# A change to a kernel

A Trainium2 kernel in Tile for eight cores. Each change is traced through the code before it is run; then its result is given, and at the end why.

## The inputs

From the reference program:

~~~python
D_MODEL = 1024
BATCH = 1
SEQ = 256
DEPTH = 1
CHUNK = 64
N_ATTN_HEADS = 8
HEAD_DIM = 64
D_ATTN = N_ATTN_HEADS * HEAD_DIM
LEFT_CHUNKS = 8
BAND = (LEFT_CHUNKS + 1) * CHUNK
REL_MAX = 128
REL_MIN = -(CHUNK - 1)
N_REL = REL_MAX - REL_MIN + 1
D_CONV = D_MODEL - D_ATTN
CONV_WIDTH = 31
D_MIX = D_ATTN + D_CONV
D_IN_COLS = 3 * D_ATTN + 2 * D_CONV
N_EXPERTS = 32
TOP_K = 4
D_EXPERT = D_MODEL
SWIGLU_ALPHA = 1.702
SWIGLU_LIMIT = 7.0
RMS_EPS = 1e-5
LN_EPS = 1e-5
kernel_name = "hymba_conformer_chunkattn_moe_block"
_drawn_inputs = setup_float32
def setup_float32(seed: int = 0) -> dict:
    key = jax.random.key(0)
    ks = jax.random.split(key, 20)
    f32 = jnp.float32
    L = DEPTH
    def nrm(k, shape, scale):
        return scale * jax.random.normal(k, shape, f32)
    return {
        "x": nrm(ks[0], (BATCH, SEQ, D_MODEL), 1.0),
        "norm_mix_g": 1.0 + nrm(ks[1], (L, D_MODEL), 0.02),
        "w_in": nrm(ks[2], (L, D_MODEL, D_IN_COLS), D_MODEL ** -0.5),
        "conv_dw_w": nrm(ks[3], (L, CONV_WIDTH, D_CONV), CONV_WIDTH ** -0.5),
        "conv_dw_b": nrm(ks[4], (L, D_CONV), 0.02),
        "conv_ln_g": 1.0 + nrm(ks[5], (L, D_CONV), 0.02),
        "conv_ln_b": nrm(ks[6], (L, D_CONV), 0.02),
        "rel_bias": nrm(ks[7], (L, N_ATTN_HEADS, N_REL), 0.1),
        "w_out": nrm(ks[8], (L, D_MIX, D_MODEL), D_MIX ** -0.5),
        "norm_ffn_g": 1.0 + nrm(ks[9], (L, D_MODEL), 0.02),
        "router_w": nrm(ks[10], (L, D_MODEL, N_EXPERTS), D_MODEL ** -0.5),
        "router_b": nrm(ks[11], (L, N_EXPERTS), 0.01),
        "exp_w_gate": nrm(ks[12], (L, N_EXPERTS, D_MODEL, D_EXPERT), D_MODEL ** -0.5),
        "exp_b_gate": nrm(ks[13], (L, N_EXPERTS, D_EXPERT), 0.02),
        "exp_w_up": nrm(ks[14], (L, N_EXPERTS, D_MODEL, D_EXPERT), D_MODEL ** -0.5),
        "exp_b_up": nrm(ks[15], (L, N_EXPERTS, D_EXPERT), 0.02),
        "exp_w_down": nrm(ks[16], (L, N_EXPERTS, D_EXPERT, D_MODEL), D_EXPERT ** -0.5),
        "exp_b_down": nrm(ks[17], (L, N_EXPERTS, D_MODEL), 0.02),
        "norm_final_g": 1.0 + nrm(ks[18], (D_MODEL,), 0.02),
    }
def setup_float32(seed=0):
    import zlib
    import numpy as np
    out = dict(_drawn_inputs(seed))
    spreads = {}
    factors = {'exp_b_gate': 6.565, 'exp_b_up': 8.0, 'exp_b_down': 6.317, 'norm_final_g': 2.904}
    for name, (base, spread) in spreads.items():
        noise = np.random.default_rng([zlib.crc32(name.encode()), seed]).standard_normal(out[name].shape)
        drawn = base * np.exp(spread * noise) if base else spread * noise
        out[name] = __import__('jax').numpy.asarray(drawn.astype(out[name].dtype))
    for name, factor in factors.items():
        out[name] = (out[name] * factor).astype(out[name].dtype)
    return out
def setup_inputs():
    return {k: jnp.asarray(v).astype(jnp.bfloat16) for k, v in setup_float32(0).items()}
~~~

## The kernel

This version passes the check below.

~~~python
import concourse.bass as bass
import concourse.tile as tile
from concourse import mybir
ACT = mybir.ActivationFunctionType
OP = mybir.AluOpType
AX = mybir.AxisListType
BF = mybir.dt.bfloat16
F32 = mybir.dt.float32
F16 = mybir.dt.float16
GROUPS = [list(range(8))]
ALL = ("core_a", "core_b", "hbm")
CAP = 64
NE = 4
LIM = 7.0
def input_shard_spec():
    return {
        "conv_dw_w": (None, None, ALL),
        "conv_dw_b": (None, ALL),
        "conv_ln_g": (None, ALL),
        "conv_ln_b": (None, ALL),
        "rel_bias": (None, ALL, None),
        "exp_w_gate": (None, ALL, None, None),
        "exp_b_gate": (None, ALL, None),
        "exp_w_up": (None, ALL, None, None),
        "exp_b_up": (None, ALL, None),
        "exp_w_down": (None, ALL, None, None),
        "exp_b_down": (None, ALL, None),
    }
def kernel(tc: tile.TileContext, ins: dict, outs: list) -> None:
    nc = tc.nc
    out = outs[0]
    pe, dve, act, pool, sp = nc.tensor, nc.vector, nc.scalar, nc.gpsimd, nc.sync
    from contextlib import ExitStack
    with ExitStack() as stack:
        cst = stack.enter_context(tc.sbuf_pool(name="cst", bufs=1))
        wrk = stack.enter_context(tc.sbuf_pool(name="wrk", bufs=1))
        c4 = stack.enter_context(tc.sbuf_pool(name="c4", bufs=5))
        wp = stack.enter_context(tc.sbuf_pool(name="wp", bufs=8))
        ps = stack.enter_context(tc.psum_pool(name="ps", bufs=1))
        dr = stack.enter_context(tc.tile_pool(name="dr", bufs=1, space=bass.MemoryType.DRAM))
        def bank(k, dt=F32, name=None):
            return ps.tile([128, 512 if dt == F32 else 1024], dt, tag=f"b{k}", name=name or f"bank{k}")
        def big(name, dt=BF):
            return c4.tile([128, 2112], dt, tag="c4", name=name)
        seq = tc.keep_in_program_order
        neghalf = cst.tile([128, 2], F32, name="neghalf")
        dve.memset(neghalf[:], -0.5)
        warm = cst.tile([128, 1], F32, name="warm")
        act.activation(out=warm[:], in_=neghalf[:, 0:1], func=ACT.Tanh)
        xt_ = big("xt")
        xt = xt_[:, 0:2048].rearrange("p (t f) -> p t f", t=2)
        for t in range(2):
            sp.dma_start(out=xt[:, t, :], in_=ins["x"][0, t * 128:(t + 1) * 128, :])
        onesb = cst.tile([128, 128], BF, name="onesb")
        dve.memset(onesb[:], 1.0)
        pid = nc.partition_id()
        w_in = ins["w_in"][0].rearrange("(k p) (b c) -> p k b c", p=128, b=5)
        wi = wrk.tile([128, 8, 5, 64], BF, tag="p5", name="wi")
        for b, eng in ((3, sp), (4, act), (0, sp), (1, act), (2, sp)):
            eng.dma_start(out=wi[:, :, b, :], in_=w_in[:, :, b, bass.ds(pid * 64, 64)])
        wo = wrk.tile([128, 1024], BF, tag="p2d", name="wo")
        gm = wrk.tile([8, 128], BF, name="gm")
        cw = wrk.tile([32, 2, 64], BF, name="cw")
        Ed = dr.tile([1, 512], BF, name="Ed")
        Bm = wrk.tile([128, 256], BF, name="Bm")
        rb_ = ins["rel_bias"][0, 0:1, :]
        def toeplitz(src, off, rows, cols):
            return bass.AP(src.tensor, src.offset + off, [[1, rows], [1, cols]])
        row = wrk.tile([1, 2432], BF, name="row")
        R_FG, R_NG, R_LG, R_LB, R_RB, R_CB = 0, 1024, 2048, 2112, 2176, 2208
        ident = cst.tile([128, 128], BF, name="ident")
        identh = cst.tile([128, 128], F16, name="identh")
        identf = cst.tile([128, 128], F32, name="identf")
        pool.affine_select(out=identh[:], in_=onesb[:], compare_op=OP.is_equal, fill=0.0, base=0, pattern=[[-1, 128]], channel_multiplier=1)
        eps = cst.tile([128, 1], F32, name="eps")
        dve.memset(eps[:], 1e-5)
        dve.memset(cw[:], 0.0)
        pool.dma_start(out=gm[:], in_=ins["norm_mix_g"][0:1, :].rearrange("o (k p) -> (o k) p", p=128))
        pool.dma_start(out=cw[0:31, 0, :], in_=ins["conv_dw_w"][0])
        pool.dma_start(out=cw[1:32, 1, :], in_=ins["conv_dw_w"][0])
        dve.tensor_copy(out=ident[:], in_=identh[:])
        dve.tensor_copy(out=identf[:], in_=identh[:])
        bg = wrk.tile([128, 128], BF, name="bg")
        bu = wrk.tile([128, 128], BF, name="bu")
        dve.memset(bg[:], 0.0)
        dve.memset(bu[:], 0.0)
        flip = cst.tile([128, 128], BF, name="flip")
        pool.affine_select(out=flip[:], in_=onesb[:], compare_op=OP.is_equal, fill=0.0, base=-127, pattern=[[1, 128]], channel_multiplier=1)
        bdn = wrk.tile([NE, 1024], BF, tag="p2e", name="bdn")
        hc = wrk.tile([128, 288], F16, name="hc")
        dve.memset(hc[:, 0:32], 0.0)
        def late_loads():
            yield lambda: sp.dma_start(out=Ed[0:1, 64:256], in_=ins["rel_bias"][0, 0:1, :])
            yield lambda: sp.dma_start(out=Ed[0:1, 0:64], in_=ins["rel_bias"][0, 0:1, 0:64])
            yield lambda: sp.dma_start(out=Ed[0:1, 256:384].unsqueeze(2), in_=ins["rel_bias"][0, 0:1, 191:192].unsqueeze(1).to_broadcast([1, 128, 1]))
            yield lambda: sp.dma_start(out=wo[0:64, :], in_=ins["w_out"][0, bass.ds(pid * 64, 64), :])
            yield lambda: sp.dma_start(out=row[0:1, R_CB:R_CB + 64], in_=ins["conv_dw_b"][0:1, :])
            yield lambda: sp.dma_start(out=Bm[:], in_=toeplitz(Ed[0:1, 0:384], 0, 128, 256))
            yield lambda: sp.dma_start(out=row[0:1, R_LG:R_LG + 64], in_=ins["conv_ln_g"][0:1, :])
            yield lambda: sp.dma_start(out=row[0:1, R_LB:R_LB + 64], in_=ins["conv_ln_b"][0:1, :])
            yield lambda: sp.dma_start(out=wo[64:128, :], in_=ins["w_out"][0, bass.ds(pid * 64 + 512, 64), :])
            yield lambda: sp.dma_start(out=bdn[:], in_=ins["exp_b_down"][0])
            yield lambda: sp.dma_start(out=bg[0:32, :], in_=ins["exp_b_gate"][0].rearrange("e (f p) -> (e f) p", p=128))
            yield lambda: sp.dma_start(out=bu[0:32, :], in_=ins["exp_b_up"][0].rearrange("e (f p) -> (e f) p", p=128))
        W = {}
        stream = []
        late = late_loads()
        def load_w(kind, e):
            t = wp.tile([128, 8, 1024], BF, tag="w", name=f"w_{kind}{e}")
            src = ins[{"g": "exp_w_gate", "u": "exp_w_up", "d": "exp_w_down"}[kind]][0, e]
            src = src.rearrange("(k p) f -> p k f", p=128)
            early = kind != "d" and e == 0
            if (kind, e) == ("d", 3):
                cuts = [(slice(0, 8), slice(i * 256, (i + 1) * 256)) for i in range(3)]
                cuts += [(slice(a, b), slice(768, 1024)) for a, b in ((0, 4), (4, 6), (6, 8))]
            elif early:
                cuts = [(slice(2 * i, 2 * i + 2), slice(0, 1024)) for i in range(4)]
            else:
                cuts = [(slice(i, i + 1), slice(0, 1024)) for i in range(8)]
            for ks, fs in cuts:
                d = sp.dma_start(out=t[:, ks, fs], in_=src[:, ks, fs])
                back = 3 if len(stream) < 10 else 4
                if len(stream) >= back:
                    tc.add_manual_dep(d.ins, stream[-back].ins.name, mybir.DependencyInfo(mybir.DependencyClass.Sync, mybir.DependencyReason.DATA), reason="pace the stream")
                stream.append(d)
                for _ in range(2 if early else len(stream) % 2):
                    nxt = next(late, None)
                    if nxt:
                        nxt()
            W[kind, e] = t
        ORDER = [(kind, e) for e in range(NE) for kind in "gu"] + [("d", e) for e in range(NE)]
        for kind, e in ORDER:
            load_w(kind, e)
        def heat(k, n):
            pj = bank(k, name="heat")
            for _ in range(n):
                seq(pe.matmul(pj[:, 0:512], lhsT=onesb[:], rhs=onesb[:].unsqueeze(1).to_broadcast([128, 4, 128]), start=True, stop=True))
        heat(7, 13)
        ss = wrk.tile([128, 4], F32, name="ss")
        junk = wrk.tile([128, 1024], BF, tag="p2a", name="junk")
        junk2 = wrk.tile([128, 1024], BF, tag="p2b", name="junk2")
        dve.memset(ss[:], 0.0)
        act.activation(out=junk[:], in_=xt[:, 0, :], func=ACT.Square, accum_out=ss[:, 0:1])
        dve.scalar_tensor_tensor(out=junk2[:, 0:640], in0=xt[:, 1, 0:640], scalar=1.0, in1=xt[:, 1, 0:640], op0=OP.mult, op1=OP.mult, accum_out=ss[:, 1:2])
        act.activation(out=junk[:, 0:384], in_=xt[:, 1, 640:1024], func=ACT.Square, accum_out=ss[:, 3:4])
        ms = wrk.tile([128, 2], F32, name="ms")
        dve.tensor_tensor(out=ms[:], in0=ss[:, 0:2], in1=ss[:, 2:4], op=OP.add)
        dve.tensor_scalar(out=ms[:], in0=ms[:], scalar1=1.0 / 1024, scalar2=1e-5, op0=OP.mult, op1=OP.add)
        rs = wrk.tile([128, 2], F32, name="rs")
        seq(pool.tensor_tensor(out=rs[:], in0=ms[:], in1=neghalf[:], op=OP.pow))
        xs_ = big("xs", F16)
        xs = xs_[:, 0:2048].rearrange("p (t f) -> p t f", t=2)
        for h in range(2):
            for t in range(2):
                sl = slice(h * 512, (h + 1) * 512)
                seq(dve.tensor_scalar(out=xs[:, t, sl], in0=xt[:, t, sl], scalar1=rs[:, t:t + 1], scalar2=None, op0=OP.mult))
        rwb = wrk.tile([128, 4, 64], BF, name="rwb")
        seq(pool.dma_start(out=row[0:1, R_FG:R_FG + 1024], in_=ins["norm_ffn_g"][0:1, :]))
        seq(pool.dma_start(out=row[0:1, R_NG:R_NG + 1024], in_=ins["norm_final_g"].rearrange("(o f) -> o f", o=1)))
        seq(pool.dma_start(out=row[0:1, R_RB:R_RB + 32], in_=ins["router_b"][0:1, :]))
        seq(pool.dma_start(out=rwb[:], in_=ins["router_w"][0].rearrange("(j m h) e -> m j (h e)", j=4, h=2)))
        utri = cst.tile([128, 128], BF, name="utri")
        pool.affine_select(out=utri[:], in_=onesb[:], compare_op=OP.is_gt, fill=0.0, base=0, pattern=[[1, 128]], channel_multiplier=-1)
        iotac = cst.tile([128, CAP], F32, name="iotac")
        pool.iota(iotac[:], pattern=[[1, CAP]], base=1, channel_multiplier=0, allow_small_or_imprecise_dtypes=True)
        pg = bank(6, BF)
        pe.transpose(pg[:, 0:8], gm[:], ident[0:8, 0:8])
        gT = wrk.tile([128, 8], F32, name="gT")
        act.copy(out=gT[:], in_=pg[:, 0:8])
        pw = bank(5, BF)
        pe.transpose(pw[:, 0:32], cw[:].rearrange("k s c -> k (s c)"), ident[0:32, 0:32])
        cwT = wrk.tile([128, 32], BF, name="cwT")
        act.mul(out=cwT[:], in_=pw[:, 0:32], mul=0.5)
        hT = big("hT", F16)[:, 0:2048].rearrange("p (k n) -> p k n", k=8)
        for k in range(8):
            pt = bank(k % 4, F16)
            for t in range(2):
                pe.transpose(pt[:, t * 128:(t + 1) * 128], xs[:, t, k * 128:(k + 1) * 128], identh[:])
            if k % 2 == 0:
                seq(dve.tensor_scalar(out=hT[:, k, :], in0=pt[:, 0:256], scalar1=gT[:, k:k + 1], scalar2=None, op0=OP.mult))
            else:
                act.activation(out=hT[:, k, :], in_=pt[:, 0:256], func=ACT.Copy, scale=gT[:, k:k + 1])
        id64 = wrk.tile([128, 64], BF, name="id64")
        with nc.allow_low_precision(reason="0/1 entries"):
            seq(dve.tensor_reduce(out=id64[:], in_=ident[:].rearrange("p (s c) -> p c s", s=2), axis=AX.X, op=OP.add))
        D = wrk.tile([128, 16, 64], BF, tag="p2c", name="D")
        seq(dve.tensor_tensor(out=D[:], in0=id64[:].unsqueeze(1).to_broadcast([128, 16, 64]),
                              in1=cwT[:].rearrange("p (u s) -> p u s", s=2)[:, :, 0:1].to_broadcast([128, 16, 64]), op=OP.mult))
        wif = wi[:].rearrange("p k b c -> p k (b c)")
        pag = bank(4)
        pqk = bank(5)
        for k in range(8):
            seq(pe.matmul(pag[:, 0:256], lhsT=wif[:, k, 192:320], rhs=hT[:, k, :], start=(k == 0), stop=(k == 7)))
        for k in range(8):
            seq(pe.matmul(pqk[:, 0:256], lhsT=wif[:, k, 0:128], rhs=hT[:, k, :], start=(k == 0), stop=(k == 7)))
        pv = bank(6)
        for t in range(2):
            for k in range(8):
                seq(pe.matmul(pv[:, t * 64:(t + 1) * 64], lhsT=hT[:, k, t * 128:(t + 1) * 128], rhs=wif[:, k, 128:192], start=(k == 0), stop=(k == 7)))
        pb = bank(0)
        for lo, n, src in ((0, 64, R_CB), (64, 64, R_LG), (128, 64, R_LB), (192, 32, R_RB)):
            pe.matmul(pb[:, lo:lo + n], lhsT=onesb[0:1, :], rhs=row[0:1, src:src + n], start=True, stop=True)
        th = wrk.tile([64, 256], F32, tag="k1a", name="th")
        act.activation(out=th[:], in_=pag[64:128, 0:256], func=ACT.Tanh, scale=0.5)
        dve.scalar_tensor_tensor(out=hc[0:64, 30:286], in0=th[:], scalar=1.0, in1=pag[0:64, 0:256], op0=OP.add, op1=OP.mult)
        dve.scalar_tensor_tensor(out=hc[64:128, 31:287], in0=th[:], scalar=1.0, in1=pag[0:64, 0:256], op0=OP.add, op1=OP.mult)
        qT = wrk.tile([64, 256], F16, name="qT")
        kT = wrk.tile([64, 256], F16, name="kT")
        act.mul(out=qT[:], in_=pqk[0:64, 0:256], mul=0.125)
        act.copy(out=kT[:], in_=pqk[64:128, 0:256])
        v = wrk.tile([128, 2, 64], F16, name="v")
        dve.tensor_copy(out=v[:].rearrange("p t c -> p (t c)"), in_=pv[:, 0:128])
        dve.memset(Bm[0:64, 0:64], -1.0e30)
        psc = bank(7)
        for lo, q0, k0, b0 in ((0, 0, 0, 0), (128, 128, 0, 128), (256, 128, 128, 0)):
            pe.matmul(psc[:, lo:lo + 128], lhsT=qT[:, q0:q0 + 128], rhs=kT[:, k0:k0 + 128], start=True, stop=False)
            pe.matmul(psc[:, lo:lo + 128], lhsT=Bm[:, b0:b0 + 128], rhs=flip[:], start=False, stop=True)
        sc = psc
        nmx = wrk.tile([128, 2], F32, name="nmx")
        sm = wrk.tile([128, 2], F32, name="sm")
        P = wrk.tile([128, 384], F16, name="P")
        rsm = wrk.tile([128, 2], F32, name="rsm")
        for t, (lo, hi) in enumerate(((0, 128), (128, 384))):
            dve.tensor_reduce(out=nmx[:, t:t + 1], in_=sc[:, lo:hi], axis=AX.X, op=OP.max, negate=True)
            act.activation(out=P[:, lo:hi], in_=sc[:, lo:hi], func=ACT.Exp, bias=nmx[:, t:t + 1], accum_out=sm[:, t:t + 1])
        pcv = bank(4)
        for t in range(2):
            for u in range(16):
                c0 = 2 * u + t * 128
                pe.matmul(pcv[:, t * 64:(t + 1) * 64], lhsT=hc[:, c0:c0 + 128], rhs=D[:, u, :], start=(u == 0), stop=(u == 15))
        cbb = wrk.tile([128, 224], F32, name="cbb")
        act.copy(out=cbb[:, 0:64], in_=pb[:, 0:64])
        act.mul(out=cbb[:, 64:192], in_=pb[:, 64:192], mul=0.5)
        act.copy(out=cbb[:, 192:224], in_=pb[:, 192:224])
        def bc2(ap):
            return ap.unsqueeze(1).to_broadcast([128, 2, 64])
        cv = wrk.tile([128, 2, 64], F32, name="cv")
        dve.tensor_tensor(out=cv[:], in0=pcv[:, 0:128].rearrange("p (t c) -> p t c", t=2), in1=bc2(cbb[:, 0:64]), op=OP.add)
        cs = wrk.tile([128, 4], F32, name="cs")
        cq = wrk.tile([128, 2, 64], F32, name="cq")
        dve.tensor_reduce(out=cs[:, 0:2], in_=cv[:], axis=AX.X, op=OP.add)
        dve.tensor_tensor(out=cq[:], in0=cv[:], in1=cv[:], op=OP.mult)
        dve.tensor_reduce(out=cs[:, 2:4], in_=cq[:], axis=AX.X, op=OP.add)
        pst = bank(6)
        pe.transpose(pst[0:4, 0:128], cs[:], identf[:])
        st = wrk.tile([4, 128], F32, name="st")
        dve.tensor_copy(out=st[:], in_=pst[0:4, 0:128])
        sta = wrk.tile([32, 128], F32, name="sta")
        with tc.collective(replica_groups=GROUPS, shared_outs=[sta[:]], sems=1, stream="s0") as cc:
            inc = cc.remote_dma_broadcast_einops(sta[:], st[:], remote_sem=cc.sems[0], repeat="R k f -> S (R k) f")
            cc.wait_inc(cc.sems[0], inc, acquire=[sta[:]])
        mix = wrk.tile([128, 2, 128], F16, name="mix")
        ppt = bank(0, F16)
        for i in range(3):
            pe.transpose(ppt[:, i * 128:(i + 1) * 128], P[:, i * 128:(i + 1) * 128], identh[:])
        PT = wrk.tile([128, 384], F16, name="PT")
        dve.tensor_copy(out=PT[:], in_=ppt[:, 0:384])
        dve.reciprocal(out=rsm[:], in_=sm[:])
        pav = bank(1)
        pe.matmul(pav[:, 0:64], lhsT=PT[:, 0:128], rhs=v[:, 0, :], start=True, stop=True)
        pe.matmul(pav[:, 64:128], lhsT=PT[:, 128:256], rhs=v[:, 0, :], start=True, stop=False)
        pe.matmul(pav[:, 64:128], lhsT=PT[:, 256:384], rhs=v[:, 1, :], start=False, stop=True)
        for t in range(2):
            act.activation(out=mix[:, t, 0:64], in_=pav[:, t * 64:(t + 1) * 64], func=ACT.Copy, scale=rsm[:, t:t + 1])
        s32 = wrk.tile([32, 4], F32, name="s32")
        dve.tensor_reduce(out=s32[:], in_=identf[0:32, 0:32].rearrange("p (r k) -> p k r", k=4), axis=AX.X, op=OP.add)
        dve.tensor_scalar(out=s32[:], in0=s32[:], scalar1=1.0 / 512, scalar2=None, op0=OP.mult)
        gb = wrk.tile([128, 2, 64], F32, name="gb")
        for t in range(2):
            dve.tensor_tensor(out=gb[:, t, :], in0=cv[:, t, :], in1=cbb[:, 64:128], op=OP.mult)
        pst2 = bank(6)
        pe.matmul(pst2[:, 0:4], lhsT=sta[:], rhs=s32[:], start=True, stop=True)
        nmu = wrk.tile([128, 2], F32, name="nmu")
        dve.tensor_scalar(out=nmu[:], in0=pst2[:, 0:2], scalar1=-1.0, scalar2=None, op0=OP.mult)
        var = wrk.tile([128, 2], F32, name="var")
        dve.tensor_tensor(out=var[:], in0=pst2[:, 0:2], in1=nmu[:], op=OP.mult)
        dve.tensor_tensor(out=var[:], in0=var[:], in1=pst2[:, 2:4], op=OP.add)
        dve.tensor_scalar(out=var[:], in0=var[:], scalar1=0.0, scalar2=1e-5, op0=OP.max, op1=OP.add)
        lrs = wrk.tile([128, 2], F32, name="lrs")
        seq(pool.tensor_tensor(out=lrs[:], in0=var[:], in1=neghalf[:], op=OP.pow))
        z = wrk.tile([128, 2, 64], F32, name="z")
        for t in range(2):
            dve.scalar_tensor_tensor(out=gb[:, t, :], in0=cbb[:, 64:128], scalar=nmu[:, t:t + 1], in1=gb[:, t, :], op0=OP.mult, op1=OP.add)
        for t in range(2):
            dve.scalar_tensor_tensor(out=z[:, t, :], in0=gb[:, t, :], scalar=lrs[:, t:t + 1], in1=cbb[:, 128:192], op0=OP.mult, op1=OP.add)
        zt = wrk.tile([128, 2, 64], F32, name="zt")
        act.activation(out=zt[:], in_=z[:], func=ACT.Tanh)
        dve.scalar_tensor_tensor(out=mix[:, :, 64:128], in0=zt[:], scalar=1.0, in1=z[:], op0=OP.add, op1=OP.mult)
        pmt = bank(2, F16)
        for t in range(2):
            pe.transpose(pmt[:, t * 128:(t + 1) * 128], mix[:, t, :], identh[:])
        mixT = wrk.tile([128, 256], F16, name="mixT")
        act.copy(out=mixT[:], in_=pmt[:, 0:256])
        part = big("part1", F16)[:, 0:2048].rearrange("p (t f) -> p t f", t=2)
        for t in range(2):
            for h in range(2):
                po = bank(3 + 2 * t + h)
                pe.matmul(po[:], lhsT=mixT[:, t * 128:(t + 1) * 128], rhs=wo[:, h * 512:(h + 1) * 512], start=True, stop=True)
                (act.copy if h else dve.tensor_copy)(out=part[:, t, h * 512:(h + 1) * 512], in_=po[:])
        recv = big("recv1", F16)[:, 0:2048].rearrange("p (t f) -> p t f", t=2)
        with tc.collective(replica_groups=GROUPS, shared_outs=[recv], sems=1, stream="s1") as cc:
            inc = cc.remote_dma_broadcast_einops(recv, part, remote_sem=cc.sems[0], rearrange="R (S a) t f -> S (R a) t f")
            cc.wait_inc(cc.sems[0], inc, acquire=[recv])
        sel16 = wrk.tile([128, 16], BF, name="sel16")
        selT = wrk.tile([128, 2, 32], BF, name="selT")
        G32 = wrk.tile([128, 32], F32, name="G32")
        G = cst.tile([128, 4, 32], F32, name="G")
        with nc.allow_low_precision(reason="0/1 entries"):
            dve.tensor_reduce(out=sel16[:], in_=ident[:].rearrange("p (r a) -> p a r", a=16), axis=AX.X, op=OP.add)
        dve.memset(selT[:], 0.0)
        selown = wrk.tile([128, 2, 32], BF, name="selown")
        dve.memset(selown[:], 0.0)
        for t in range(2):
            dve.tensor_copy(out=selown[:, t, t * 16:(t + 1) * 16], in_=ident[:, bass.ds(pid * 16, 16)])
        for t in range(2):
            pool.tensor_copy(out=selT[:, t, t * 16:(t + 1) * 16], in_=sel16[:])
        dve.tensor_reduce(out=G32[:], in_=identf[:].rearrange("p (j i) -> p i j", i=32), axis=AX.X, op=OP.add)
        pool.tensor_copy(out=G[:], in_=G32[:].unsqueeze(1).to_broadcast([128, 4, 32]))
        pgl = bank(7)
        for i, r in enumerate((R_FG, R_NG)):
            for j in range(4):
                pe.matmul(pgl[32 * j:32 * j + 32, i * 256:(i + 1) * 256], lhsT=onesb[0:1, 0:32], rhs=row[0:1, r + j * 256:r + (j + 1) * 256],
                          start=True, stop=True, tile_position=(0, 32 * j), skip_group_check=True)
        gL = wrk.tile([128, 2, 256], F32, name="gL")
        act.copy(out=gL[:].rearrange("p i c -> p (i c)"), in_=pgl[:])
        def sum_senders(pt, src):
            for t in range(2):
                for j in range(4):
                    pe.matmul(pt[32 * j:32 * j + 32, 0:256], lhsT=selT[:, t, :], rhs=src[:, t, j * 256:(j + 1) * 256],
                              start=(t == 0), stop=(t == 1), tile_position=(0, 32 * j), skip_group_check=True)
        rw = wrk.tile([128, 4, 2, 32], F32, name="rw")
        pool.tensor_copy(out=rw[:].rearrange("m j h e -> m j (h e)"), in_=rwb[:])
        px2 = bank(7, name="px2")
        for t in range(2):
            for j in range(4):
                pe.matmul(px2[32 * j:32 * j + 32, 0:256], lhsT=selown[:, t, :], rhs=xt[:, t, j * 256:(j + 1) * 256],
                          start=(t == 0), stop=False, tile_position=(0, 32 * j), skip_group_check=True)
        for t in range(2):
            for j in range(4):
                pe.matmul(px2[32 * j:32 * j + 32, 0:256], lhsT=selT[:, t, :], rhs=recv[:, t, j * 256:(j + 1) * 256],
                          start=False, stop=(t == 1), tile_position=(0, 32 * j), skip_group_check=True)
        tL = wrk.tile([128, 256], F32, tag="k1b", name="tL")
        dve.tensor_tensor(out=tL[:], in0=px2[:, 0:256], in1=gL[:, 0, :], op=OP.mult)
        ptt = bank(2)
        for h in range(2):
            pe.transpose(ptt[:, h * 128:(h + 1) * 128], tL[:].rearrange("p (m h) -> p h m", h=2)[:, h, :], identf[:])
        sq = wrk.tile([128, 256], F32, tag="sq", name="sq")
        s1x = wrk.tile([128, 1], F32, name="s1x")
        act.activation(out=sq[:], in_=px2[:, 0:256], func=ACT.Square, accum_out=s1x[:])
        tT = wrk.tile([128, 2, 4, 32], F32, tag="k1c", name="tT")
        dve.tensor_copy(out=tT[:].rearrange("p h j i -> p (h j i)"), in_=ptt[:, 0:256])
        psb = bank(1)
        seq(pe.matmul(psb[:, 0:1], lhsT=G[:].rearrange("p j i -> p (j i)"), rhs=s1x[:], start=True, stop=True))
        plg = bank(3)
        for k in range(8):
            seq(pe.matmul(plg[0:32, 0:32], lhsT=tT[:, k % 2, k // 2, :], rhs=rw[:, k // 2, k % 2, :], start=(k == 0), stop=(k == 7)))
        s2x = wrk.tile([128, 1], F32, name="s2x")
        dve.tensor_scalar(out=s2x[:], in0=psb[:, 0:1], scalar1=1.0 / 1024, scalar2=1e-5, op0=OP.mult, op1=OP.add)
        r2 = wrk.tile([128, 1], F32, name="r2")
        seq(pool.tensor_tensor(out=r2[:], in0=s2x[:], in1=neghalf[:, 0:1], op=OP.pow))
        town = wrk.tile([32, 1024], BF, name="town")
        for j in range(4):
            sl = slice(32 * j, 32 * j + 32)
            if j % 2:
                act.activation(out=town[:, j * 256:(j + 1) * 256], in_=tL[sl, :], func=ACT.Copy, scale=r2[sl, :])
            else:
                dve.tensor_scalar(out=town[:, j * 256:(j + 1) * 256], in0=tL[sl, :], scalar1=r2[sl, :], scalar2=None, op0=OP.mult)
        tall = big("tall")[:, 0:2048].rearrange("p (t f) -> p t f", t=2)
        with tc.collective(replica_groups=GROUPS, shared_outs=[tall], sems=1, stream="s2") as cc:
            tinc = cc.remote_dma_broadcast_einops(tall, town[:], remote_sem=cc.sems[0], repeat="R (t a) f -> S (R a) t f", sizes={"t": 2})
            seq(cc.last_trigger)
            cc.wait_inc(cc.sems[0], tinc, acquire=[tall])
        lg = wrk.tile([32, 32], F32, name="lg")
        dve.scalar_tensor_tensor(out=lg[:], in0=plg[0:32, 0:32], scalar=r2[0:32, :], in1=cbb[0:32, 192:224], op0=OP.mult, op1=OP.add)
        m8 = wrk.tile([32, 8], F32, name="m8")
        dve.max(out=m8[:], in_=lg[:])
        nm = wrk.tile([32, 1], F32, name="nm")
        dve.tensor_scalar(out=nm[:], in0=m8[:, 0:1], scalar1=-1.0, scalar2=None, op0=OP.mult)
        ex = wrk.tile([32, 32], F32, name="ex")
        act.activation(out=ex[:], in_=lg[:], func=ACT.Exp, bias=nm[:])
        em = wrk.tile([32, 32], F32, name="em")
        es = wrk.tile([32, 1], F32, name="es")
        dve.scalar_tensor_tensor(out=em[:], in0=lg[:], scalar=m8[:, 3:4], in1=ex[:], op0=OP.is_ge, op1=OP.mult, accum_out=es[:])
        er = wrk.tile([32, 1], F32, name="er")
        dve.reciprocal(out=er[:], in_=es[:])
        cown = wrk.tile([32, 32], F32, name="cown")
        dve.tensor_scalar(out=cown[:], in0=em[:], scalar1=er[:], scalar2=None, op0=OP.mult)
        call = wrk.tile([128, 2, 32], F32, name="call")
        with tc.collective(replica_groups=GROUPS, shared_outs=[call[:]], sems=1, stream="s6") as cc:
            inc = cc.remote_dma_broadcast_einops(call[:], cown[:], remote_sem=cc.sems[0], repeat="R (t a) f -> S (R a) t f", sizes={"t": 2})
            seq(cc.last_trigger)
            cc.wait_inc(cc.sems[0], inc, acquire=[call[:]])
        xrB = wrk.tile([128, 256], F32, name="xrB")
        act.copy(out=xrB[:], in_=px2[:, 0:256])
        heat(5, 6)
        mine = call[:, :, bass.ds(pid * NE, NE)]
        mask = wrk.tile([128, 2, NE], BF, name="mask")
        dve.tensor_scalar(out=mask[:], in0=mine, scalar1=0.0, scalar2=None, op0=OP.is_gt)
        ppos = bank(6)
        pe.matmul(ppos[:, 0:NE], lhsT=utri[:], rhs=mask[:, 0, :], start=True, stop=True)
        pe.matmul(ppos[:, NE:2 * NE], lhsT=utri[:], rhs=mask[:, 1, :], start=True, stop=False)
        pe.matmul(ppos[:, NE:2 * NE], lhsT=onesb[:], rhs=mask[:, 0, :], start=False, stop=True)
        pos = wrk.tile([128, 2, NE], F32, name="pos")
        dve.scalar_tensor_tensor(out=pos[:], in0=ppos[:, 0:2 * NE].rearrange("p (t e) -> p t e", t=2), scalar=1.0, in1=mask[:], op0=OP.add, op1=OP.mult)
        S = wrk.tile([128, 2, NE, CAP], BF, name="S")
        for t in range(2):
            dve.tensor_tensor(out=S[:, t], in0=iotac[:].unsqueeze(1).to_broadcast([128, NE, CAP]),
                              in1=pos[:, t, :].unsqueeze(2).to_broadcast([128, NE, CAP]), op=OP.is_equal)
        combh = wrk.tile([128, 2, NE], BF, name="combh")
        dve.tensor_scalar(out=combh[:], in0=mine, scalar1=0.5, scalar2=None, op0=OP.mult)
        pcb = bank(5, BF)
        for t in range(2):
            pe.transpose(pcb[0:NE, t * 128:(t + 1) * 128], combh[:, t, :], ident[:])
        cbT = wrk.tile([NE, 256], BF, name="cbT")
        act.mul(out=cbT[:], in_=pcb[0:NE, 0:256], mul=2.0)
        Sw = wrk.tile([128, 2, NE, 2, CAP], BF, tag="p2d", name="Sw")
        for t in range(2):
            for d in range(2):
                pool.tensor_tensor(out=Sw[:, t, :, d, :], in0=S[:, t], in1=combh[:, t, :].unsqueeze(2).to_broadcast([128, NE, CAP]), op=OP.mult)
        xe = big("xe")[:, 0:2048].rearrange("p (k n) -> p k n", k=8)
        for kk in range(4):
            pgt = bank(kk)
            for k2 in range(2):
                k = 2 * kk + k2
                for t in range(2):
                    pe.matmul(pgt[:, k2 * 256:(k2 + 1) * 256], lhsT=tall[:, t, k * 128:(k + 1) * 128],
                              rhs=S[:, t].rearrange("p e c -> p (e c)"), start=(t == 0), stop=(t == 1))
            (act.copy if kk % 2 else dve.tensor_copy)(out=xe[:, 2 * kk:2 * kk + 2, :].rearrange("p k n -> p (k n)"), in_=pgt[:])
        ohot = wrk.tile([128, 32, CAP], BF, tag="p5", name="ohot")
        pool.tensor_copy(out=ohot[:], in_=ident[:, 0:32].unsqueeze(2).to_broadcast([128, 32, CAP]))
        SwT = wrk.tile([128, NE, 256], BF, name="SwT")
        def build_swt(e):
            pw_ = bank(6, BF)
            for t in range(2):
                pe.transpose(pw_[:, t * 128:(t + 1) * 128], Sw[:, t, e].rearrange("p d c -> p (d c)"), ident[:])
            act.copy(out=SwT[:, e, :], in_=pw_[:, 0:256])
        hid = {}
        accA = accC = accB = None
        def gate_up(e):
            pgu = []
            for kind, brows, bk in (("g", bg, 4), ("u", bu, 5)):
                p = bank(bk, name=f"p{kind}")
                w = W[kind, e]
                for f in range(8):
                    o = p[:, f * CAP:(f + 1) * CAP]
                    pe.matmul(o, lhsT=brows[:], rhs=ohot[:, e * 8 + f, :], start=True, stop=False)
                    for k in range(8):
                        pe.matmul(o, lhsT=w[:, k, f * 128:(f + 1) * 128], rhs=xe[:, k, e * CAP:(e + 1) * CAP],
                                  start=False, stop=(k == 7))
                pgu.append(p)
            g = wrk.tile([128, 512], F32, tag="p2a", name="g")
            dve.tensor_scalar(out=g[:], in0=pgu[0][:], scalar1=LIM, scalar2=None, op0=OP.min)
            t_ = wrk.tile([128, 512], F32, tag="p2b", name="t")
            act.activation(out=t_[:], in_=g[:], func=ACT.Tanh, scale=0.851)
            u = wrk.tile([128, 512], F32, tag="p2c", name="u")
            dve.tensor_scalar(out=u[:], in0=pgu[1][:], scalar1=LIM, scalar2=-LIM, op0=OP.min, op1=OP.max)
            dve.scalar_tensor_tensor(out=u[:], in0=u[:], scalar=1.0, in1=g[:], op0=OP.add, op1=OP.mult)
            h = wrk.tile([128, 8, CAP], BF, tag=f"hid{e}", name="hid")
            dve.scalar_tensor_tensor(out=h[:].rearrange("p f c -> p (f c)"), in0=t_[:], scalar=1.0, in1=u[:], op0=OP.add, op1=OP.mult)
            hid[e] = h
            if e == NE - 1:
                act.activation(out=warm[:], in_=t_[:, 0:1], func=ACT.Sqrt, scale=0.0, bias=eps[:])
        def down(e):
            py = bank(6 if e % 2 == 0 else 4, name="py")
            w = W["d", e]
            for k in range(8):
                for h in range(2):
                    pe.matmul(py[64 * h:64 * h + 64, :], lhsT=hid[e][:, k, :], rhs=w[:, k, h * 512:(h + 1) * 512],
                              start=(k == 0), stop=(k == 7), tile_position=(0, 64 * h), skip_group_check=True)
            y = wrk.tile([128, 512], BF, tag=f"y{e % 2}", name="y")
            dve.tensor_copy(out=y[:, 0:256], in_=py[:, 0:256])
            act.copy(out=y[:, 256:512], in_=py[:, 256:512])
            return y
        def combine(e, y):
            for t in range(2):
                ts = slice(t * 128, (t + 1) * 128)
                seq(pe.matmul(accA[t][:], lhsT=SwT[0:64, e, ts], rhs=y[0:64, :], start=False, stop=False, skip_group_check=True))
                pe.matmul(accC[:, t * 256:(t + 1) * 256], lhsT=SwT[64:128, e, ts], rhs=y[64:128, 0:256], start=False, stop=False, skip_group_check=True)
                pe.matmul(accB[t][:, 0:256], lhsT=SwT[64:128, e, ts], rhs=y[64:128, 256:512], start=False, stop=False, skip_group_check=True)
        parts = [big("partA")[:, 0:1024].rearrange("p (t f) -> p t f", t=2),
                 wrk.tile([128, 2, 256], BF, name="partC")[:], wrk.tile([128, 2, 256], BF, name="partB")[:]]
        yz = [wrk.tile([128, 256], BF, name=f"yz{i}") for i in range(2)]
        for i in range(2):
            pool.memset(yz[i][:], 0.0)
        def down_q(q):
            e = NE - 1
            w = W["d", e]
            py = [bank(6, name="pyq0"), bank(4, name="pyq1")]
            for k in range(8):
                for h in range(2):
                    c0 = q * 256 + h * 128
                    mm = pe.matmul(py[h][64 * h:64 * h + 64, 0:128], lhsT=hid[e][:, k, :], rhs=w[:, k, c0:c0 + 128],
                                   start=(k == 0), stop=(k == 7), tile_position=(0, 64 * h), skip_group_check=True)
                    if k + h == 0:
                        seq(mm)
            y = yz[q % 2]
            dve.tensor_copy(out=y[0:64, 0:128], in_=py[0][0:64, 0:128])
            act.copy(out=y[64:128, 128:256], in_=py[1][64:128, 0:128])
        def acc_of(q, t):
            return accA[t][:, q * 256:(q + 1) * 256] if q < 2 else accC[:, t * 256:(t + 1) * 256] if q == 2 else accB[t][:, 0:256]
        def combine_q(q):
            for t in range(2):
                seq(pe.matmul(acc_of(q, t), lhsT=SwT[:, NE - 1, t * 128:(t + 1) * 128], rhs=yz[q % 2][:], start=False, stop=True, skip_group_check=True))
        for e in range(NE):
            build_swt(e)
        for e in range(NE):
            gate_up(e)
        accA = [bank(0, name="accA0"), bank(1, name="accA1")]
        accC = bank(2, name="accC")
        accB = [bank(3, name="accB0"), bank(5, name="accB1")]
        for t in range(2):
            cl = cbT[:, t * 128:(t + 1) * 128]
            for o, c0, n, first in ((accA[t][:], 0, 512, True), (accC[:, t * 256:(t + 1) * 256], 512, 256, t == 0), (accB[t][:, 0:256], 768, 256, True)):
                seq(pe.matmul(o, lhsT=cl, rhs=bdn[:, c0:c0 + n], start=first, stop=False, skip_group_check=True))
        y = down(0)
        for e in range(1, NE - 1):
            y2 = down(e)
            combine(e - 1, y)
            y = y2
        down_q(0)
        combine(NE - 2, y)
        down_q(1)
        combine_q(0)
        down_q(2)
        combine_q(1)
        for t in range(2):
            seq((act.copy if t else dve.tensor_copy)(out=parts[0][:, t, :], in_=accA[t][:]))
        down_q(3)
        combine_q(2)
        seq(act.copy(out=parts[1].rearrange("p t f -> p (t f)"), in_=accC[:]))
        combine_q(3)
        for t in range(2):
            seq((act.copy if t else dve.tensor_copy)(out=parts[2][:, t, :], in_=accB[t][:, 0:256]))
        triggers = []
        def in_turn(tr):
            if triggers:
                tc.add_manual_dep(tr.ins, triggers[-1].ins.name, mybir.DependencyInfo(mybir.DependencyClass.NoSync, mybir.DependencyReason.DATA), reason="exchanges in turn")
            triggers.append(tr)
        recvs = [big("recvA")[:, 0:1024].rearrange("p (t f) -> p t f", t=2),
                 wrk.tile([128, 2, 256], BF, tag="k1b", name="recvC")[:], wrk.tile([128, 2, 256], BF, tag="k1c", name="recvB")[:]]
        ev = big("every")[:, 0:2048].rearrange("p (t f) -> p t f", t=2)
        rse = wrk.tile([128, 2, 1], F32, name="rse")
        s1 = wrk.tile([128, 1], F32, name="s1")
        sq3 = wrk.tile([128, 256], F32, tag="sq", name="sq3")
        x3g = wrk.tile([128, 256], BF, name="x3g")
        def reduce_scatter(n):
            with tc.collective(replica_groups=GROUPS, shared_outs=[recvs[n]], sems=1, stream=f"rs{n}") as cc:
                inc = cc.remote_dma_broadcast_einops(recvs[n], parts[n], remote_sem=cc.sems[0], rearrange="R (S a) t f -> S (R a) t f")
                in_turn(cc.last_trigger)
                cc.wait_inc(cc.sems[0], inc, acquire=[recvs[n]])
        def add_up(pt, n, js):
            for t in range(2):
                for j in js:
                    pe.matmul(pt[32 * j:32 * j + 32, 0:256], lhsT=selT[:, t, :], rhs=recvs[n][:, t, (j - js[0]) * 256:(j - js[0] + 1) * 256],
                              start=False, stop=(t == 1), tile_position=(0, 32 * j), skip_group_check=True)
        def gather(j0, j1):
            evh = ev[:, :, j0 * 256:j1 * 256]
            with tc.collective(replica_groups=GROUPS, shared_outs=[evh], sems=1, stream=f"ag{j0}") as cc:
                inc = 0
                for j in range(j0, j1):
                    inc += cc.remote_dma_broadcast_einops(ev[:, :, j * 256:(j + 1) * 256], x3g[32 * j:32 * j + 32, :], remote_sem=cc.sems[0],
                                                          repeat="R (t a) f -> S (R a) t f", sizes={"t": 2})
                    in_turn(cc.last_trigger)
                cc.wait_inc(cc.sems[0], inc, acquire=[evh])
        px3b = bank(6, name="px3b")
        pe.matmul(px3b[:, 0:256], lhsT=identf[:], rhs=xrB[:], start=True, stop=False, skip_group_check=True)
        std = wrk.tile([128, 1], F32, name="std")
        rst = wrk.tile([128, 1], F32, name="rst")
        msA = wrk.tile([128, 1], F32, name="msA")
        pss = bank(4)
        for n in range(3):
            reduce_scatter(n)
        for n, (j0, j1) in enumerate(((0, 2), (2, 3), (3, 4))):
            sl = slice(32 * j0, 32 * j1)
            add_up(px3b, n, range(j0, j1))
            add_up(px2, n, range(j0, j1))
            seq(act.activation(out=sq3[sl, :], in_=px3b[sl, 0:256], func=ACT.Square, accum_out=s1[sl, :]))
            seq(dve.tensor_tensor(out=x3g[sl, :], in0=px2[sl, 0:256], in1=gL[sl, 1, :], op=OP.mult))
            gather(j0, j1)
            if n == 1:
                seq(pe.matmul(pss[:, 0:1], lhsT=G[0:96].rearrange("p j i -> p (j i)"), rhs=s1[0:96, :], start=True, stop=True))
                seq(dve.tensor_scalar(out=msA[:], in0=pss[:, 0:1], scalar1=1.0 / 1024, scalar2=1e-5, op0=OP.mult, op1=OP.add))
        hi = slice(96, 128)
        act.activation(out=std[hi, :], in_=s1[hi, :], func=ACT.Sqrt, scale=1.0 / 1024, bias=msA[hi, :])
        dve.reciprocal(out=rst[hi, :], in_=std[hi, :])
        with tc.collective(replica_groups=GROUPS, shared_outs=[rse[:]], sems=1, stream="agr") as cc:
            inc = cc.remote_dma_broadcast_einops(rse[:], rst[hi, :], remote_sem=cc.sems[0], repeat="R (t a) f -> S (R a) t f", sizes={"t": 2})
            in_turn(cc.last_trigger)
            cc.wait_inc(cc.sems[0], inc, acquire=[rse[:]])
        fin = [wrk.tile([128, 1024], BF, tag=f"p2{chr(97 + t)}", name=f"fin{t}") for t in range(2)]
        for t in range(2):
            for h, eng in ((0, sp), (1, act)):
                sl = slice(h * 512, (h + 1) * 512)
                dve.tensor_scalar(out=fin[t][:, sl], in0=ev[:, t, sl], scalar1=rse[:, t, :], scalar2=None, op0=OP.mult)
                eng.dma_start(out=out[0, t * 128:(t + 1) * 128, sl], in_=fin[t][:, sl])
~~~

## The check

Each version is built for the chip and then run in the instruction-level simulator with its race detector on. The run must end, and the outputs must be finite and agree with the reference within bounds. A version can fail by a data race, a semaphore race, a deadlock, NaN or inf, wrong values, a read of memory that it has not written, or a refusal by the build. The simulator fills memory that was never written with NaN and refuses most reads of bytes that still belong to an earlier tile. Tile gives a tile its slot at its first write; tiles of one tag take their slots in the order in which the code first writes them, while other ready work may be reordered; a deadlock over slots is found when the kernel is built.

## Change 1, to the kernel above

~~~diff
--- before.py
+++ after.py
@@ -482,16 +482,18 @@
         yz = [wrk.tile([128, 256], BF, name=f"yz{i}") for i in range(2)]
         for i in range(2):
             pool.memset(yz[i][:], 0.0)
-        def down_q(q):
+        def down_q(q, between=None):
             e = NE - 1
             w = W["d", e]
             py = [bank(6, name="pyq0"), bank(4, name="pyq1")]
             for k in range(8):
+                if k == 4 and between:
+                    between()
                 for h in range(2):
                     c0 = q * 256 + h * 128
                     mm = pe.matmul(py[h][64 * h:64 * h + 64, 0:128], lhsT=hid[e][:, k, :], rhs=w[:, k, c0:c0 + 128],
                                    start=(k == 0), stop=(k == 7), tile_position=(0, 64 * h), skip_group_check=True)
-                    if k + h == 0:
+                    if k % 4 + h == 0:
                         seq(mm)
             y = yz[q % 2]
             dve.tensor_copy(out=y[0:64, 0:128], in_=py[0][0:64, 0:128])
@@ -525,9 +527,10 @@
         combine_q(1)
         for t in range(2):
             seq((act.copy if t else dve.tensor_copy)(out=parts[0][:, t, :], in_=accA[t][:]))
-        down_q(3)
-        combine_q(2)
-        seq(act.copy(out=parts[1].rearrange("p t f -> p (t f)"), in_=accC[:]))
+        def third():
+            combine_q(2)
+            seq(act.copy(out=parts[1].rearrange("p t f -> p (t f)"), in_=accC[:]))
+        down_q(3, third)
         combine_q(3)
         for t in range(2):
             seq((act.copy if t else dve.tensor_copy)(out=parts[2][:, t, :], in_=accB[t][:, 0:256]))
@@ -553,6 +556,14 @@
                 for j in js:
                     pe.matmul(pt[32 * j:32 * j + 32, 0:256], lhsT=selT[:, t, :], rhs=recvs[n][:, t, (j - js[0]) * 256:(j - js[0] + 1) * 256],
                               start=False, stop=(t == 1), tile_position=(0, 32 * j), skip_group_check=True)
+        sqp = [(slice(0, 64), slice(0, 256)), (slice(96, 128), slice(256, 512)), (slice(96, 128), slice(0, 256))]
+        def add_up_sq(n, js):
+            p, c = sqp[n]
+            for t in range(2):
+                for j in js:
+                    o = 32 * j if n == 0 else 96
+                    pe.matmul(px3b[o:o + 32, c], lhsT=selT[:, t, :], rhs=recvs[n][:, t, (j - js[0]) * 256:(j - js[0] + 1) * 256],
+                              start=False, stop=(t == 1), tile_position=(0, o), skip_group_check=True)
         def gather(j0, j1):
             evh = ev[:, :, j0 * 256:j1 * 256]
             with tc.collective(replica_groups=GROUPS, shared_outs=[evh], sems=1, stream=f"ag{j0}") as cc:
@@ -563,25 +574,31 @@
                     in_turn(cc.last_trigger)
                 cc.wait_inc(cc.sems[0], inc, acquire=[evh])
         px3b = bank(6, name="px3b")
-        pe.matmul(px3b[:, 0:256], lhsT=identf[:], rhs=xrB[:], start=True, stop=False, skip_group_check=True)
+        pe.matmul(px3b[0:64, 0:256], lhsT=identf[0:64, 0:64], rhs=xrB[0:64, :], start=True, stop=False, tile_position=(0, 0), skip_group_check=True)
+        pe.matmul(px3b[96:128, 0:256], lhsT=identf[96:128, 96:128], rhs=xrB[96:128, :], start=True, stop=False, tile_position=(96, 96), skip_group_check=True)
+        seq(pe.matmul(px3b[96:128, 256:512], lhsT=identf[64:96, 64:96], rhs=xrB[64:96, :], start=False, stop=False, tile_position=(64, 96), skip_group_check=True))
         std = wrk.tile([128, 1], F32, name="std")
         rst = wrk.tile([128, 1], F32, name="rst")
         msA = wrk.tile([128, 1], F32, name="msA")
         pss = bank(4)
         for n in range(3):
             reduce_scatter(n)
+        hi = slice(96, 128)
+        ssq = wrk.tile([128, 3], F32, name="ssq")
         for n, (j0, j1) in enumerate(((0, 2), (2, 3), (3, 4))):
             sl = slice(32 * j0, 32 * j1)
-            add_up(px3b, n, range(j0, j1))
+            add_up_sq(n, range(j0, j1))
             add_up(px2, n, range(j0, j1))
-            seq(act.activation(out=sq3[sl, :], in_=px3b[sl, 0:256], func=ACT.Square, accum_out=s1[sl, :]))
+            p, c = sqp[n]
+            seq(act.activation(out=sq3[p, :], in_=px3b[p, c], func=ACT.Square, accum_out=ssq[p, n:n + 1]))
             seq(dve.tensor_tensor(out=x3g[sl, :], in0=px2[sl, 0:256], in1=gL[sl, 1, :], op=OP.mult))
             gather(j0, j1)
+            if n == 0:
+                seq(pe.matmul(pss[:, 0:1], lhsT=G[0:64].rearrange("p j i -> p (j i)"), rhs=ssq[0:64, 0:1], start=True, stop=True))
+                seq(dve.tensor_scalar(out=msA[:], in0=pss[:, 0:1], scalar1=1.0 / 1024, scalar2=1e-5, op0=OP.mult, op1=OP.add))
             if n == 1:
-                seq(pe.matmul(pss[:, 0:1], lhsT=G[0:96].rearrange("p j i -> p (j i)"), rhs=s1[0:96, :], start=True, stop=True))
-                seq(dve.tensor_scalar(out=msA[:], in0=pss[:, 0:1], scalar1=1.0 / 1024, scalar2=1e-5, op0=OP.mult, op1=OP.add))
-        hi = slice(96, 128)
-        act.activation(out=std[hi, :], in_=s1[hi, :], func=ACT.Sqrt, scale=1.0 / 1024, bias=msA[hi, :])
+                seq(dve.scalar_tensor_tensor(out=msA[hi, :], in0=ssq[hi, 1:2], scalar=1.0 / 1024, in1=msA[hi, :], op0=OP.mult, op1=OP.add))
+        act.activation(out=std[hi, :], in_=ssq[hi, 2:3], func=ACT.Sqrt, scale=1.0 / 1024, bias=msA[hi, :])
         dve.reciprocal(out=rst[hi, :], in_=std[hi, :])
         with tc.collective(replica_groups=GROUPS, shared_outs=[rse[:]], sems=1, stream="agr") as cc:
             inc = cc.remote_dma_broadcast_einops(rse[:], rst[hi, :], remote_sem=cc.sems[0], repeat="R (t a) f -> S (R a) t f", sizes={"t": 2})
~~~

### Trace

1. Hunks in diff order.
   - `down_q(q, between=None)`: calls `between()` at k == 4, and `seq` now falls on k = 0 and k = 4 (h = 0). Banks 6 and 4, `yz`.
   - `third()`: `combine_q(2)` and the `accC` copy move inside `down_q(3)`. Bank 2, `parts[1]`.
   - `sqp` and `add_up_sq`: the sums for squaring go to `px3b` (bank 6), partitions 0:64 columns 0:256, and partitions 96:128 in both column halves.
   - `px3b` seeding: one K=128 identity matmul becomes three, two with row tiles 0 and 96 and a third with row tile 64.
   - `ssq` [128, 3] replaces `s1` in use. `hi` moves up. `pss` (bank 4) is summed after n = 0, and `msA[hi]` is extended after n = 1.

2. `down_q(3, third)`. At k = 0..3 it issues eight matmuls into bank 6 partitions 0:64 and bank 4 partitions 64:128. At k = 4 `combine_q(2)` issues two matmuls into `accC`, bank 2. Then k = 4..7 finish with `start=False`. Does the interruption spoil the open groups? `combine_q(2)` writes bank 2 only and uses `start=False`, so it clears no bits in banks 6 or 4. The groups continue intact.

3. Does `combine_q(2)` read the right `yz`? `yz[0]` was filled by `down_q(2)`'s copies, and `down_q(3)` writes `yz[1]`, whose reader `combine_q(1)` was written earlier. The `accC` copy follows both t in the code and reads what they wrote, so the data dependency orders it. For q = 0..2 `between` is None, and the extra `seq` at k = 4 names an instruction already in program order. The chain k=0, `combine_q(2)`, k=4 has no backward edge: `combine_q(2)` needs `down_q(2)`'s copies, not `down_q(3)`'s. No deadlock here.

4. Numbers in the new square sums. The layout of `px2` is partition 32j+i for column block j and own token i.
   - n = 0, j = 0, 1: `o = 32 * j`, columns 0:256, seeded from `xrB[0:64]`.
   - n = 1, j = 2: o = 96, columns 256:512, seeded from `xrB[64:96]` through `identf[64:96, 64:96]`, a 32×32 identity.
   - n = 2, j = 3: o = 96, columns 0:256, seeded from `xrB[96:128]`.
   
   The slice `(j - js[0]) * 256` is 0 and 256 for n = 0 and 0 for the others, matching `recvs` widths 512, 256, 256. Token i always lands on partition 96+i or 32j+i, so the values match.

5. Norm arithmetic. `G[0:64]` summed against `ssq[0:64, 0:1]` gives each of 128 partitions the sum for its i over j = 0, 1. `msA` is that over 1024 plus 1e-5. After n = 1, `msA[hi]` gains `ssq[hi, 1:2]`/1024. `std` adds `ssq[hi, 2:3]`/1024. The total over four blocks is complete, with epsilon once. Every `ssq` part read was written by an `accum_out` earlier: [0:64, 0], [96:128, 1], [96:128, 2]. No unwritten `ssq` byte is read. The added `scalar_tensor_tensor` starts both inputs at partition 96, so they share a quadrant.

6. Written bits in bank 6. The first seed clears quadrants 0 and 1, and the second clears quadrant 3 over the whole 2 KiB bank. The third has `start=False` on columns 256:512 of quadrant 3. The Trainium skill's PSUM page says a matmul without the flag overwrites where the bit is clear, so the third overwrites provided it follows the second. The second needs bank 6 and `xrB`; the third needs these plus its `seq` predecessors, so it cannot become ready earlier and comes later in the code. Order closes. Quadrant 2 of `px3b` is never read: `sqp` names 0:64 and 96:128 only.

7. ACT reads against PE writes. At n = 2 PE writes quadrant 3 columns 0:256 of bank 6, while ACT may still read columns 256:512 for n = 1. Different engines on one bank of one tensor are serialized by the dependency tracker. `sq3[96:128]` is written twice, both times by ACT, with no reader. These close.

8. Operand legality of the seeds. K = 32 with `lhsT` and `rhs` both starting at partition 64 or 96, and output at 96: `tile_position=(64, 96)` and `(96, 96)` agree with operand starts. K = 64 at (0, 0) also agrees. All are fp32 with 256 columns, inside one bank. `s1` keeps an allocation but has no access left, which needs no slot.

9. Are the three seeds safe against each other? They use row tiles 0–63, 96–127 and 64–95, which are disjoint, and all write bank 6. The second and third both write quadrant 3:
   `px3b[96:128, 0:256]`, `tile_position=(96, 96)`
   `px3b[96:128, 256:512]`, `tile_position=(64, 96)`.
   The Trainium skill's PSUM page says that different row tiles may not access one bank at the same time, that software must synchronise them, and that two TensorE writes from different row tiles of one mode into one bank × quadrant raise `PSUM_COLLISION`, disjoint bytes or not. Both are 32×32 tiles.

10. What orders them? The third has `seq`, which fixes queue position. Nothing makes it wait for the second to finish. The TensorE page describes disjoint row tiles as running concurrently, starts a few ns apart, so queue order is not enough. Tile's automatic bank protection gives two TensorE instructions queue order only, and leaves exactly this case across row tiles unprotected.

11. Could a full-array matmul fall between second and third and separate them? The first two lack `seq`. They need only the DVE copy out of `pyq0`, while `combine_q(3)` also needs the ACT copy out of `pyq1`, behind the `accC` copy. The first two may therefore be placed ahead of `combine_q(3)`, and its K = 128 matmuls, if they also come before the third, would occupy all rows in between. That placement depends on the schedule, and it adds no wait between the quadrant-3 pair. The first and second stay neighbours in the code in either case, with row tiles 0–63 and 96–127 in one bank, though different quadrants.

12. Do other matmuls conflict? `add_up_sq` uses K = 128, which overlaps every row tile and depends on the seeds' bytes. `pss` with K = 64 writes bank 4 alone. The replaced seed had K = 128 with a single row tile, so this hazard is new.

13. Weighing. The arithmetic, slots, written bits and the split `down_q(3)` all close. The remaining fault is the seeding of `px3b` from disjoint row tiles into one bank, two of them into quadrant 3, with queue order alone between them. It is possible rather than certain. The forecast is a PSUM bank conflict, with a pass as the near alternative.

Verdict before the run: it fails with a data race (chance of passing: 45 in 100).

### Result

The version failed with a data race.

~~~text
concourse.bass_interp.WorkerRaceCondition: Worker process crashed during simulation: 1 (exit code 1), 2 (exit code 1), 3 (exit code 1), 4 (exit code 1), 5 (exit code 1), 6 (exit code 1), 7 (exit code 1), 8 (exit code 1)
Worker 1 raised bass_rust.PsumBankConflict: PSUM bank conflict (core 0): PE WRITE(px3b_1532) and the earlier PE WRITE(px3b_1532) both use PSUM bank 1, partitions 96-127, and nothing orders them: the earlier instruction is PE instruction #1807 and engine PE is only synchronized with PE instructions through #1801. PSUM collision: two Tensor Engine matmuls from different row tiles (stationary operands at SBUF partitions 96 and 64, tiling mode 32x32) write the same PSUM bank quadrant (partitions 96-127 and 96-127) without ordering. The PE array runs different row tiles of one tiling mode concurren [cut]
Prior Instruction I-1534 :  PE Matmult out=[dt.float32@px3b_1532_set+49152:[[512, 32], [1, 256]]] in=[dt.float32@xrB_638_set+24576:[[256, 32], [1, 256]], dt.float32@identf_141_set+12384:[[128, 32], [1, 32]]] start_tensor_calc=True stop_tensor_calc=False tile_size=(32, 32) tile_position=(96, 96)  layer=timed_kernel
Current Instruction I-1535 :  PE Matmult out=[dt.float32@px3b_1532_set+49408:[[512, 32], [1, 256]]] in=[dt.float32@xrB_638_set+16384:[[256, 32], [1, 256]], dt.float32@identf_141_set+8256:[[128, 32], [1, 32]]] start_tensor_calc=False stop_tensor_calc=False tile_size=(32, 32) tile_position=(64, 96)  layer=timed_kernel
Prior Instruction Traceback:
File "kernel.py", line 578, in kernel
pe.matmul(px3b[96:128, 0:256], lhsT=identf[96:128, 96:128], rhs=xrB[96:128, :], start=True, stop=False, tile_position=(96, 96), skip_group_check=True)
~~~

## Trying a fix

Steps 9 and 10 found this fault. The message, cut near its end, gives PE instruction #1807 (I-1534, SBUF partition 96) as the earlier write and I-1535 (partition 64) as the current one; PE is synchronized only through #1801. All three seeds need one common row tile.

~~~diff
--- before.py
+++ after.py
@@ -575,7 +575,7 @@
                 cc.wait_inc(cc.sems[0], inc, acquire=[evh])
         px3b = bank(6, name="px3b")
-        pe.matmul(px3b[0:64, 0:256], lhsT=identf[0:64, 0:64], rhs=xrB[0:64, :], start=True, stop=False, tile_position=(0, 0), skip_group_check=True)
-        pe.matmul(px3b[96:128, 0:256], lhsT=identf[96:128, 96:128], rhs=xrB[96:128, :], start=True, stop=False, tile_position=(96, 96), skip_group_check=True)
-        seq(pe.matmul(px3b[96:128, 256:512], lhsT=identf[64:96, 64:96], rhs=xrB[64:96, :], start=False, stop=False, tile_position=(64, 96), skip_group_check=True))
+        pe.matmul(px3b[0:64, 0:256], lhsT=identf[:, 0:64], rhs=xrB[:], start=True, stop=False, tile_position=(0, 0), skip_group_check=True)
+        pe.matmul(px3b[96:128, 0:256], lhsT=identf[:, 96:128], rhs=xrB[:], start=True, stop=False, tile_position=(0, 96), skip_group_check=True)
+        seq(pe.matmul(px3b[96:128, 256:512], lhsT=identf[:, 64:96], rhs=xrB[:], start=False, stop=False, tile_position=(0, 96), skip_group_check=True))
         std = wrk.tile([128, 1], F32, name="std")
         rst = wrk.tile([128, 1], F32, name="rst")
~~~

With K = 128 every seed occupies all rows, so no two lie in different row tiles. Columns 64:96 of `identf` pick rows 64 to 95 of `xrB`, and 96:128 the rest, so the values stay the same; the other products are zero times finite numbers. The third seed still follows the clearing second one. The remaining risk is a later fault in the untested tail that this message hid, or a refusal of fp32 at `(0, 96)`; both look small. Chance of passing: 88 in 100.

The patched version passed the check.

The patched version passed, so the check accepts the three full-height seeds, the fp32 tiles at `(0, 96)` and the tail behind them; it was not run on a chip. The patch cures the fault: the two seeds of quadrant 3 now share one full-height row tile. "All three seeds need one common row tile" goes further than the message, which names only those two; the first writes quadrants 0 and 1, and no run tested its line alone.

## Why change 1 failed

The rule that decides the case, from the PSUM and TensorE pages of the Trainium skill, is that different row tiles of one tiling mode run concurrently and software must order their writes to one bank and quadrant; disjoint columns do not help. The old seed, `lhsT=identf[:]`, was protected by its full-height operand.

The fault is not only the simulator's: the skill reports error 1004 for such writes at four or more fp32 columns per matmul, and here there are 256.

The trace in hindsight. Steps 9 and 10 decided it and hold. Step 11 left open whether `combine_q(3)` would fall between the second and third seeds; the result settles that nothing ordered them, so step 13's "possible rather than certain" became an actual failure. The result reports nothing about the first seed, which writes other quadrants of the bank. The placement of the three blocks of `xrB` in step 4 and the written bits in step 6 carry over to the patched version, which keeps both and passes.

To carry over. When a full-height matmul is split into pieces whose stationary operands start at different partitions, check that no two pieces of one tiling mode write the same PSUM bank and quadrant without a wait or an explicit drain; program order on TensorE does not separate different row tiles of one mode.
